# A change to a kernel

A Trainium2 kernel in raw Bass. Each change is traced through the code before it is run; then its result is given, and at the end why.

## The inputs

From the reference program:

~~~python
D_MODEL = 1024
BATCH = 1
SEQ = 512
DEPTH = 1
N_HEADS = 16
HEAD_DIM = 64
N_KV = 4
HPG = N_HEADS // N_KV
ATTN_DIM = N_HEADS * HEAD_DIM
KV_DIM = N_KV * HEAD_DIM
CMP_BLOCK = 32
CMP_STRIDE = 16
CMP_HIDDEN = 256
SEL_BLOCK = 64
N_SEL = 16
WINDOW = 512
Q_BLOCK = 128
FORCE_BONUS = 1e4
LRU_WIDTH = 1024
LRU_BLOCKS = 16
LRU_BW = LRU_WIDTH // LRU_BLOCKS
CONV_W = 4
LRU_C = 8.0
D_FF = -(-8 * D_MODEL // 768) * 256
IN_DIM = ATTN_DIM + 6 * KV_DIM + 3 * N_HEADS + 2 * LRU_WIDTH + 2 * D_MODEL
EPS = 1e-6
DEPTH_2 = 2
CHUNK = 64
QBLK = 128
POOL_WIDTH = D_MODEL
POOL_GROUPS = 4
POOL_GROUP = POOL_WIDTH // POOL_GROUPS
POOL_WINDOWS = (2, 4, 8, 16)
DIFF_QK_DIM = 128
DIFF_V_DIM = 2 * DIFF_QK_DIM
DIFF_HEADS = D_MODEL // DIFF_V_DIM
DIFF_QK_WIDTH = DIFF_HEADS * 2 * DIFF_QK_DIM
DIFF_V_WIDTH = DIFF_HEADS * DIFF_V_DIM
ROT_DIM = DIFF_QK_DIM // 4
ROPE_THETA = 500000.0
N_BRANCHES = 2
IN_WIDTH = POOL_WIDTH + 2 * DIFF_QK_WIDTH + DIFF_V_WIDTH + N_BRANCHES * D_MODEL
def setup_inputs(seed=0):
    out = dict(first_inputs(seed))
    for name, value in second_inputs(seed + 1).items():
        if name != "x":
            out[name + "_2"] = value
    return out
def setup_inputs(seed=0):
    import zlib
    import numpy as np
    out = dict(_drawn_inputs(seed))
    spreads = {}
    factors = {'norm1_g': 4.325,
     'q_norm_g': 8.0,
     'k_norm_g': 8.0,
     'cmp_pos_k': 8.0,
     'cmp_b1_k': 8.0,
     'cmp_b2_k': 21.795,
     'cmp_b1_v': 23.353,
     'cmp_b2_v': 8.0,
     'lru_ba': 8.0,
     'lru_bi': 8.0,
     'norm2_g': 3.099,
     'norm1_g_2': 2.991,
     'q_norm_g_2': 7.037,
     'k_norm_g_2': 6.734,
     'lam_k1_2': 3.096,
     'subln_g_2': 35.154,
     'pool_scale_2': 5.596,
     'norm2_g_2': 3.45}
    for name, (base, spread) in spreads.items():
        noise = np.random.default_rng([zlib.crc32(name.encode()), seed]).standard_normal(out[name].shape)
        drawn = base * np.exp(spread * noise) if base else spread * noise
        out[name] = __import__('jax').numpy.asarray(drawn.astype(out[name].dtype))
    for name, factor in factors.items():
        out[name] = (out[name] * factor).astype(out[name].dtype)
    return out
~~~

## The kernel

This version passes the check below. Parts that the changes do not touch are left out, as marked.

~~~python
from contextlib import ExitStack
import numpy as np
import concourse.bass as bass
from concourse import mybir
F32 = mybir.dt.float32
F32R = mybir.dt.float32r
ALU = mybir.AluOpType
ACT = mybir.ActivationFunctionType
AX = mybir.AxisListType
P = 128
T = 512
TT = T // P
# ... lines 13 to 25 left out
RAW, SPLIT = 4, 2
# ... lines 27 to 32 left out
C_KV, C_Q0, C_CK, C_Q1, C_CV, C_Q2, C_LRU, C_MIX, C_WO, C_GU, C_DN, C_B2 = np.cumsum(
# ... lines 34 to 116 left out
    at = CONST["edge"].start
# ... lines 118 to 125 left out
class Steps:
    def __init__(self, sem, names):
        self.sem, self.names = sem, {x: i for i, x in enumerate(names)}
    def at(self, n, name=None):
        return n * len(self.names) + (len(self.names) if name is None else self.names[name] + 1)
# ... lines 131 to 142 left out
def build(nc, a, out):
    with ExitStack() as ctx:
# ... lines 145 to 158 left out
        wraw = keep(RAW, KT * P)
# ... lines 160 to 226 left out
        pl.at = before_pair + 36352
# ... lines 228 to 231 left out
        pl.at = before_pair + 38400
# ... lines 233 to 265 left out
        qn = pl(2, T)
        rope = pl(2, 4 * ROT)
        tab = pl(2, TT, 2, ROT)
        rows2 = pl(2, 32)
        ctok = pl(16)
        before_pool2 = pl.at
        ur = pl(2, T + 16)
        ya, yb = pl(T + 16), pl(T + 16)
        assert base + pl.at <= con2_at - 2 * KT * P * 4
        pl = Plan(before_pool2)
        mg2 = pl(2, T)
        mt2 = pl(T)
        pl = Plan()
        yout = pl(TT, D)
        pl = Plan()
        hid = pl(2, FT, T, dt=F32R)
        hid_raw = place([FT, T], F32, base)
        gate2 = pl(2, T)
        sum2 = pl(2 * KT // 2 * P)
        assert base + pl.at <= con2_at - 2 * KT * P * 4
        pl = Plan(FT * T * 4)
        xe = pl(2, 3, KT // 2, T // 2, dt=F32R)
        wraw2 = pl(4, KT // 2 * 2 * P)
        sum1 = pl(KT // 2 * 2 * P)
        assert pl.at == 2 * FT * T * 4
        first_product, fifth_product = sq[:, 0, :], hid_raw[:, FT - 1, :]
        even2, odd_low, odd_high = sq[:, :, :].rearrange("p a t -> p (a t)"), sq[:, 1, T // 2:T], gate2[:, :, :].rearrange("p a t -> p (a t)")
        def pb(name, *shape):
            return ctx.enter_context(nc.psum_tensor(name, [P] + list(shape), F32))
        psA = pb("psA", 2, T)
        psB = pb("psB", 5, T)
        psO = pb("psO", T)
        psS, psT = psB[:, 0:2, :], psB[:, 2:5, :]
        def half(h):
            return wsp[:, h].rearrange("p h k n -> p h (k n)")
        def hidden_bank(kv, m):
# ... lines 302 to 307 stand in the diff
        def quad_raw(q):
            return (wraw2, wraw)[q % 2]
        def ring(i):
            return (psA[:, 0, :], psA[:, 1, :], psT[:, 1, :], psT[:, 2, :])[i % 4]
        def lru_ring(i):
            return (psA[:, 1, :], psA[:, 0, :], psT[:, 1, :], psT[:, 2, :])[i % 4]
        def pT2():
            return psB[:, 0:3, :].rearrange("p b t -> p (b t)")[:, 0:1280]
        ident, ones, blk = con[:, CONST["ident"]], con[:, CONST["ones"]], con[:, CONST["blk"]]
        wload = [sem(f"weights_loaded{s}") for s in range(RAW)]
        w_hi = steps("weights_hi", ["all"])
        w_lo = steps("weights_lo", ["all"])
        used = steps("chunk_used", ["all"])
        drained = steps("tile_drained", ["all"])
        x_in = [sem(f"x_loaded{q}") for q in range(4)]
        c_in = sem("constants_loaded")
        c2_in = sem("constants2_loaded")
        p_in = sem("parameters_loaded")
        g1_in = sem("first_gain_loaded")
        g_in = sem("small_weights_loaded")
        lw_in = sem("lru_weights_loaded")
        su_pe = steps("setup_transposed", ["one"])
        su_dve = steps("setup_vector", ["one"])
        res_act = steps("residual_scalar", ["hi", "square"])
        res_dve = steps("residual_vector", ["lo", "sum"])
        nm_pe = steps("norm_sums", ["sum"])
        nm_act = steps("norm_scalar", ["log", "root", "root2"])
        nm_dve = steps("norm_vector", ["newton", "scale", "zero"])
        hn_act = steps("headnorm_scalar", ["square", "log", "root", "root2", "hi0", "hi1"])
        hn_pe = steps("headnorm_sums", ["sum"])
        hn_dve = steps("headnorm_vector", ["newton", "scale", "apply", "lo0", "lo1"])
        cg_dve = steps("small_split_vector", ["gw_lo", "w2_lo0", "w2_lo1", "gates"])
        cg_hi = steps("small_split_scalar", ["gw", "w2"])
        cg_pe = steps("gate_products", ["gates", "transposed"])
        cg_act = steps("gate_sigmoid", ["all"])
        e_act = steps("blocks_scalar", ["hi", "even", "odd"])
# ... lines 344 to 384 left out
        ot_pe = steps("pair_output", ["all"])
        oh_act = steps("pair_output_hi", ["all"])
        ol_dve = steps("pair_output_lo", ["all"])
# ... lines 388 to 473 left out
        def _(sp):
            def load(c, s, parts, dst=None, settle=False, free=False):
# ... lines 476 to 479 left out
                slot = wraw[:, s, :].rearrange("p (k n) -> p k n", n=P)
                for lo, hi, src in parts:
                    sp.dma_start(slot[:, lo:hi, :] if dst is None else dst(slot, lo), src).then_inc(wload[s], 16)
# ... lines 483 to 570 left out
            def lru_load(c, parts, dst=None):
                load(C_LRU + c, c % RAW, parts, dst)
# ... lines 573 to 642 left out
        def _(pool):
            def split(c, rnd, s, w=None, back=SPLIT):
                pool.wait_ge(wload[s], rnd * 32 + 32)
                if back and (not isinstance(c, int) or c >= back):
                    pool.wait_ge(used.sem, used.at(c - back))
                if not isinstance(c, int):
                    settled(pool)
                w = half(s % SPLIT) if w is None else w
                nc.gpsimd.tensor_tensor(w[:, 0], wraw[:, s], ones[:, 0:1].broadcast_to([P, KT * P]), ALU.mult).then_inc(w_hi.sem, 1)
                pool.wait_ge(w_hi.sem, w_hi.at(c))
                nc.gpsimd.tensor_tensor(w[:, 1], wraw[:, s], hi_f(w[:, 0]), ALU.subtract).then_inc(w_lo.sem, 1)
# ... lines 654 to 656 left out
            for c in range(RAW, C_Q0):
                pool.wait_ge(w_hi.sem, w_hi.at(c))
                nc.gpsimd.tensor_tensor(half(c % SPLIT)[:, 1], wraw[:, c % RAW], hi_f(half(c % SPLIT)[:, 0]), ALU.subtract).then_inc(w_lo.sem, 1)
# ... lines 660 to 667 left out
            def query_lo(n, hd):
# ... lines 669 to 671 left out
                elif hd == 0:
# ... lines 673 to 710 left out
            pool.wait_ge(w_hi.sem, w_hi.at(C_Q2 - 1))
# ... lines 712 to 732 left out
            pool.wait_ge(w_hi.sem, w_hi.at(C_WO + 1))
            pool.wait_ge(w_lo.sem, w_lo.at(C_WO + 1))
            def quads(c, g, loads, stage, n):
# ... lines 736 to 757 left out
                def low(q, x):
                    at = place_of(q, x)
                    pool.wait_ge(w_hi.sem, w_hi.at(c + at))
# ... lines 761 to 780 left out
            with pool.Fori(0, LAYERS) as l:
                c0, r0 = l * C_LAYER + C_B2, l * (R_LAYER // RAW) + R_B2 // RAW
                pool.wait_ge(w_hi.sem, w_hi.at(c0 - 1))
# ... lines 784 to 790 left out
        def tail_pe(pe, chunk, free, proj, norm, split_by, c0, t0, src, ready, k, n, g, x0, stage, f0):
# ... lines 792 to 798 left out
            def product(q, x):
# ... lines 800 to 810 left out
                i.then_inc(used.sem, 1)
            for q in range(QUADS):
                for x in products_of(q):
                    if x == A11 and q:
                        pe.wait_ge(fs_dve.sem, fs_dve.at(g + (q - 1), "g1"))
                    elif x == A11:
                        pe.wait_ge(drained.sem, drained.at(t0 + 6))
                        pe.wait_ge(res_dve.sem, res_dve.at(n + 6, "lo"))
                    elif x == S1 and q:
                        pe.wait_ge(fs_dve.sem, fs_dve.at(g + (q - 1), "g2"))
                    elif x == S1:
                        pe.wait_ge(res_dve.sem, res_dve.at(n + 6))
                    elif x == S2 and q:
                        pe.wait_ge(fs_dve.sem, fs_dve.at(g + (q - 1), "h2"))
                    elif x == S2:
                        pe.wait_ge(res_dve.sem, res_dve.at(n + 7))
                    elif x == S4:
                        pe.wait_ge(fs_act.sem, fs_act.at(g + q, "fifth"))
                    elif x == A12:
# ... lines 830 to 832 left out
                    elif x == A22 and q:
                        pe.wait_ge(fs_dve.sem, fs_dve.at(g + (q - 1), "h1"))
                    elif x == S3:
# ... lines 836 to 840 left out
            def down(i, m, first):
                free(t1 + i * 2 + m)
                for q in range(3):
                    s = 3 * m + q
                    rows = min(KT, FT - q * KT)
                    def pairs(kt):
# ... lines 847 to 849 left out
                        elif kt % 2 == 0:
# ... lines 851 to 858 left out
        def attention_pe(pe, three, ahead, compress, hidden_transposes, second_layer, compressed_norm):
            mm = nc.tensor.matmul
            def query(n, kts):
# ... lines 862 to 869 left out
                if kts[-1] == KT - 1:
                    i.then_inc(used.sem, 1)
# ... lines 872 to 878 left out
            def scores(U, xs):
# ... lines 880 to 882 left out
                for x in xs:
# ... lines 884 to 886 left out
                    elif U:
# ... lines 888 to 900 left out
            def values(U):
                n, hd, br = U // 4, U % 4 // 2, U % 2
                if U % 4 == 1 and n:
                    pe.wait_ge(ol_dve.sem, ol_dve.at(n - 1))
                elif U:
# ... lines 906 to 982 left out
            def lru_first(kts):
                if kts[0] == 0:
                    pe.wait_ge(w_lo.sem, w_lo.at(C_LRU))
                    pe.wait_ge(cm_dve.sem, cm_dve.at(7, "add"))
                w = slots1[0]
                for kt in kts:
                    i = three(lru_ring(0), lambda h: w[:, h, kt * P:(kt + 1) * P], lambda h: xg[:, h, kt, :], kt == 0, kt == KT - 1, True)
                if kts[-1] == KT - 1:
                    i.then_inc(used.sem, 1)
# ... lines 992 to 1002 left out
        def _(pe):
            mm = nc.tensor.matmul
            def chunk(c, s, dst, rhs, kts=KT, first=True, last=True, ready=None, slot=None):
                pe.wait_ge(w_lo.sem, w_lo.at(c))
                w = half(s % SPLIT) if slot is None else slot
                for kt in range(kts):
                    if ready is not None:
# ... lines 1010 to 1013 left out
                i.then_inc(used.sem, 1)
# ... lines 1015 to 1127 left out
                pe.wait_ge(e_twice, 32)
                pe.wait_ge(po_dve.sem, po_dve.at(0))
            def compress(kv, s):
                if s == 0:
                    pe.wait_ge(vt_dve.sem, vt_dve.at(2 + kv))
                c = compression_chunk(kv, s)
                pe.wait_ge(w_lo.sem, w_lo.at(c))
                w = half(c % SPLIT)
                for k in range(4):
                    kt = 4 * s + k
                    e = (E1, E2)[kt // KT][kv]
                    i = three(psT[:, (2, 0)[kv], 0:HID], lambda h: e[:, h, kt % KT::8], lambda h: w[:, h, k * HID:(k + 1) * HID],
                              kt == 0, kt == 15)
                i.then_inc(used.sem, 1)
            def hidden_transposes(kv):
                pe.wait_ge(hr_dve.sem, hr_dve.at(kv))
                pe.wait_ge(cg_act.sem, cg_act.at(0))
                for m in range(2):
                    i = nc.tensor.transpose(hidden_bank(kv, m), hraw[:, kv, m * P:(m + 1) * P], ident)
                i.then_inc(ht_pe.sem, 1)
            def second_layer(kv):
                pe.wait_ge(drained.sem, drained.at(T_CMP + 2 * kv + 1))
                if kv == 0:
                    for kt in range(2):
                        i = three(psT[:, 1, 0:P], lambda h: w2[:, 0, h, kt, :], lambda h: hidr[:, 0, h, kt, :], kt == 0, kt == 1)
                else:
                    for g in range(GROUPS):
                        for kt in range(2):
                            i = three(psT[0:32, 0, 256 + g * HD:256 + (g + 1) * HD],
                                      lambda h: hidr[:, 1, h, kt, 32 * g:32 * g + 32],
                                      lambda h: w2[:, 1, h, kt, 0:HD], kt == 0, kt == 1)
                i.then_inc(kv_pe.sem, 1)
            def compressed_norm():
                pe.wait_ge(hn_dve.sem, hn_dve.at(3, "newton"))
                headnorm(4, blk, P, hraw[:, 0, 0:P])
            pair_output = attention_pe(pe, three, ahead, compress, hidden_transposes, second_layer, compressed_norm)
# ... lines 1164 to 1170 stand in the diff
                    i = three(lru_ring(c), lambda h: w[:, h, kt * P:(kt + 1) * P], lambda h: rhs(h, kt), kt == 0, kt == KT - 1, True)
                i.then_inc(used.sem, 1)
            def lru_products(m):
                pe.wait_ge(lf_dve.sem, lf_dve.at(m, "w1"))
                for w in range(2):
                    i = three(psS[:, w, :], lambda h: bd[:, h, w, :], lambda h: xcr[:, h, :], True, True)
                i.then_inc(lr_pe.sem, 1)
            for m in range(KT):
                for x in range(3):
                    if m or x:
                        lru_proj(4 * m + x)
                    if m == 0 and x == 1:
# ... lines 1183 to 1188 stand in the diff
            lru_proj(lru_gate(0))
            lru_proj(lru_gate(1))
            pe.wait_ge(lb_dve.sem, lb_dve.at(KT - 2))
            for m in range(KT):
                lru_proj(lru_out(m), lambda h, kt: lruT[:, h, kt, :], None if m else KT - 1)
                if m + 2 < KT:
                    lru_proj(lru_gate(m + 2))
            tail_pe(pe, chunk, free, proj, norm, split_by, C_WO, T_WO, attnT, split_by(mx_dve, 0), 1, 8, 0, 0, 0, 0)
            with pe.Fori(0, LAYERS) as l:
                c0, t0 = l * C_LAYER + C_B2, l * T_LAYER + T_B2
                n0 = l * HEADS2
                def take(i):
                    if i < 2:
                        pe.wait_ge(drained.sem, drained.at(t0 + (i - 2)))
                    elif i >= 4:
                        pe.wait_ge(drained.sem, drained.at(t0 + (i - 4)))
                def weights(c):
                    pe.wait_ge(w_lo.sem, w_lo.at(c0 + c))
                    return slots2[c % 3]
                def rows(x, n, j, kts=range(4), ready=None):
                    c, t = CHUNK2[x, n, j], TILE2[x, n]
                    if kts[0] == 0:
                        weights(c)
                        if j == 0:
                            take(t)
                            take(t + 1)
                    w = slots2[c % 3]
                    for k in kts:
                        kt = 4 * j + k
                        if ready is not None:
                            ready(kt)
                        for q in range(TT):
                            for m, (xh, wh) in enumerate(((0, 0), (0, 1), (1, 0))):
                                i = mm(ring(t + q // 2)[:, q % 2 * V2:(q % 2 + 1) * V2], xg[:, xh, kt, q * P:(q + 1) * P],
                                       w[:, wh, k * V2:(k + 1) * V2], start=kt == 0 and q % 2 == 0 and m == 0,
                                       stop=kt == KT - 1 and q % 2 == 1 and m == 2, skip_group_check=True)
                    if kts[-1] == 3:
                        i.then_inc(used.sem, 1)
                def columns(key, kts=range(KT)):
# ... lines 1228 to 1234 left out
                    if kts[-1] == KT - 1:
                        i.then_inc(used.sem, 1)
                def pool_products(g):
# ... lines 1238 to 1245 left out
                    i.then_inc(used.sem, 1)
# ... lines 1247 to 1337 left out
        def _(dve):
# ... lines 1339 to 1344 left out
            def drain(c, t, s, dst):
                dve.wait_ge(used.sem, used.at(c))
# ... lines 1347 to 1349 left out
            def residual(n, m, s, gain, add, c=None):
                x = xT[:, :, :].rearrange("p k t -> p (k t)")[:, bass.ds(m * T, T)]
                g2 = flat(xg)
                if add:
                    dve.wait_ge(used.sem, used.at(c))
# ... lines 1355 to 1358 left out
                if add is False and n:
# ... lines 1360 to 1445 left out
            def softplus():
                dve.wait_ge(sp_act.sem, 1)
                link(v.tensor_scalar(f1, z, 2.0, None, ALU.add))
                link(v.reciprocal(f2, f1))
                link(v.tensor_tensor(f1, z, f2, ALU.mult))
                link(v.tensor_tensor(f2, f1, f1, ALU.mult))
                link(v.tensor_scalar(f3, f2, 1.0 / 19, None, ALU.mult))
                for odd in (17, 15, 13, 11, 9, 7, 5, 3):
                    link(v.scalar_tensor_tensor(f3, f3, 1.0 / odd, f2, ALU.add, ALU.mult))
                link(v.scalar_tensor_tensor(f3, f3, 1.0, f1, ALU.add, ALU.mult))
                link(v.tensor_scalar(f1, lam, -8.0, 0.0, ALU.mult, ALU.max))
                link(v.scalar_tensor_tensor(small[:, 0:8], f3, 16.0, f1, ALU.mult, ALU.add))
                link(v.tensor_scalar(small[:, 8:16], small[:, 0:8], -1.0, None, ALU.mult))
# ... lines 1459 to 1462 left out
            def hidden_raw(kv):
                dve.wait_ge(used.sem, used.at(compression_chunk(kv, 3)))
# ... lines 1465 to 1497 left out
            def block_weight_lo(c):
                if c == C_CK:
                    dve.wait_ge(w_lo.sem, w_lo.at(C_Q0))
                dve.wait_ge(w_hi.sem, w_hi.at(c))
                w = half(c % SPLIT)
                v.tensor_tensor(w[:, 1], wraw[:, c % RAW], hi_f(w[:, 0]), ALU.subtract).then_inc(w_lo.sem, 1)
# ... lines 1504 to 1573 left out
            def out_lo(n):
                dve.wait_ge(oh_act.sem, oh_act.at(n))
                v.tensor_tensor(attnT[:, 1, n, :], psO[:, :], hi_f(attnT[:, 0, n, :]), ALU.subtract).then_inc(ol_dve.sem, 1)
# ... lines 1577 to 1612 left out
            block_weight_lo(C + 7)
            maxima(0, (0, 1))
            block_weight_lo(C + 8)
            maxima(0, (2, 3))
            dve.wait_ge(kv_pe.sem, kv_pe.at(0, "k"))
            v.tensor_scalar(kcraw[:, :], psT[:, 1, 0:P], pcol("b2k"), None, ALU.add).then_inc(kv_dve.sem, 1)
            hidden_raw(1)
            hidden_bias(2)
            hidden_bias(3)
            hidden_lo(2)
            hidden_lo(3)
            maxima(1, (0, 1))
            dve.wait_ge(kv_pe.sem, kv_pe.at(0, "v"))
            v.tensor_tensor(vcraw[0:32], psT[0:32, 0, 256:512].rearrange("p (g d) -> p g d", d=HD),
                            b2v[0:32, :].unsqueeze(1).broadcast_to([32, GROUPS, HD]), ALU.add).then_inc(kv_dve.sem, 1)
            maxima(1, (2, 3))
            dve.wait_ge(kv_dve.sem, kv_dve.at(0, "v"))
            dve.wait_ge(pad_dve.sem, pad_dve.at(0, "vc"))
            def diagonal(h, b):
                return vc[32 * b:32 * b + 32, h, :, b * HD:(b + 1) * HD]
            for b in range(2):
                v.tensor_copy(diagonal(0, b), vcraw[0:32, b::2, :]).then_inc(kv_dve.sem, 1)
            for b in range(2):
                dve.wait_ge(kv_dve.sem, kv_dve.at(0, f"v_hi{b}"))
                if b:
                    v.tensor_copy(vcraw2[32:64], vcraw[0:32]).then_inc(kv_dve.sem, 1)
                    dve.wait_ge(kv_dve.sem, kv_dve.at(0, "v_moved"))
                src = (vcraw, vcraw2)[b][32 * b:32 * b + 32, b::2, :]
                v.tensor_tensor(diagonal(1, b), src, hi_f(diagonal(0, b)), ALU.subtract).then_inc(kv_dve.sem, 1)
            for hd in range(2):
                v.memset(PTc[hd][HD:P, :].bitcast(F32), 0.0).then_inc(pad_dve.sem, 1)
            dve.wait_ge(ql_pool.sem, ql_pool.at(0))
            low = slice(HD, P)
            headnorm(4, kcraw[:, :], pcol("kg", 0), [("hi1", low, cols, kc[low, cols], kc[low, cols])
                                                     for cols in (slice(0, HD), slice(HD, P))], HD, P)
            def weight_lo1(c):
# ... lines 1649 to 1655 stand in the diff
                unit(U, [], [], [(c_biased, n)] + [(query_newton, n + 1)] * (not last))
                unit(U + 1, [(c_maxima, n)] + [(query_apply, n + 1)] * (not last), [(out_lo, n - 1)] * (0 < n < 6), [(weight_lo1, 0)] * last, [(out_lo, n - 1)] * (n >= 6))
# ... lines 1658 to 1663 stand in the diff
            dve.wait_ge(lw_dve.sem, lw_dve.at(0))
            def col(name, i):
                return par[:, bass.ds(i + PAR[name].start, 1)]
            def lru_drain(c, dst):
                dve.wait_ge(used.sem, used.at(C_LRU + c))
                v.scalar_tensor_tensor(dst, lru_ring(c), -0.5, c_rs[:, :], ALU.mult, ALU.mult).then_inc(drained.sem, 1)
            def lru_taps(m):
                def own(name):
                    dve.wait_ge(lf_dve.sem, lf_dve.at(m, name))
                if m:
                    dve.wait_ge(lf_dve.sem, lf_dve.at(m - 1))
                    dve.wait_ge(lb_dve.sem, lb_dve.at(m - 1, "ix"))
                lru_drain(4 * m, lx[:, 3:T + 3])
                dve.wait_ge(drained.sem, drained.at(T_LRU + 4 * m))
                v.tensor_scalar(xc[:, :], lx[:, 3:T + 3], pcol("cw", m + 3 * KT), pcol("cb", m), ALU.mult, ALU.add).then_inc(lf_dve.sem, 1)
                for k in range(3):
                    own(f"tap{k}")
                    v.scalar_tensor_tensor(xc[:, :], lx[:, 2 - k:T + 2 - k], pcol("cw", m + (2 - k) * KT), xc[:, :],
                                           ALU.mult, ALU.add).then_inc(lf_dve.sem, 1)
            def lru_lo(m):
                dve.wait_ge(lf_act.sem, lf_act.at(m, "hi"))
                v.tensor_tensor(xcr[:, 1], xc[:, :], hi_f(xcr[:, 0]), ALU.subtract).then_inc(lf_dve.sem, 1)
                dve.wait_ge(lw_in, 32)
                for b in range(2):
                    rows = slice(b * HD, (b + 1) * HD)
                    dve.wait_ge(lf_act.sem, lf_act.at(m, f"w{b}"))
                    v.tensor_tensor(bd[rows, 1, :, rows], lruw[rows, :, m, :], hi_f(bd[rows, 0, :, rows]), ALU.subtract).then_inc(lf_dve.sem, 1)
            def lru_mix(m):
                dve.wait_ge(used.sem, used.at(C_LRU + 4 * m + 3))
                dve.wait_ge(lb_act.sem, lb_act.at(m, "gate"))
                v.tensor_tensor(mixT[:, m, :], mg, lru_ring(4 * m + 3), ALU.mult).then_inc(drained.sem, 1)
            def lru_own(m, name):
                dve.wait_ge(lb_dve.sem, lb_dve.at(m, name))
            def lru_ratio(m):
                dve.wait_ge(lb_act.sem, lb_act.at(m, "i"))
                v.tensor_tensor(i_[:, :], i_[:, :], xc[:, :], ALU.mult).then_inc(lb_dve.sem, 1)
                dve.wait_ge(lb_act.sem, lb_act.at(m, "square"))
                if m:
                    lru_own(m - 1, "out_lo")
                v.scalar_tensor_tensor(u_[:, :], psT[:, 0, :], 1.0, t_[:, :], ALU.add, ALU.mult).then_inc(lb_dve.sem, 1)
            def lru_scan(m):
                dve.wait_ge(lb_act.sem, lb_act.at(m, "root"))
                lru_own(m, "ix")
                v.tensor_tensor(u_[:, :], t_[:, :], i_[:, :], ALU.mult).then_inc(lb_dve.sem, 1)
                lru_own(m, "b")
                v.tensor_tensor_scan(i_[:, :], a_[:, :], u_[:, :], 0.0, ALU.mult, ALU.add).then_inc(lb_dve.sem, 1)
            def lru_output(m):
                lru_own(m, "scan")
                dve.wait_ge(lf_act.sem, lf_act.at(m, "gelu"))
                v.tensor_tensor(u_[:, :], i_[:, :], gl[m % 2], ALU.mult).then_inc(lb_dve.sem, 1)
# ... lines 1714 to 1734 stand in the diff
                if m:
                    lru_output_lo(m - 1)
                weight_lo1(4 * m + 5)
            m = KT - 1
            lru_mix(m)
            weight_lo1(4 * m + 6)
            lru_ratio(m)
            dve.wait_ge(drained.sem, drained.at(T_LRU + 4 * m + 3))
            lru_drain(lru_gate(0), sq[:, 0, :])
            weight_lo1(4 * m + 7)
            lru_scan(m)
            lru_drain(lru_gate(1), sq[:, 1, :])
            weight_lo1(4 * m + 8)
            lru_output(m)
            lru_own(m, "out")
            link(v.memset(acc[:, :], 0.0))
            lru_output_lo(m)
            weight_lo1(4 * m + 9)
            for m in range(KT):
                dve.wait_ge(used.sem, used.at(C_LRU + lru_out(m)))
                dve.wait_ge(mg_act.sem, mg_act.at(m))
                v.tensor_tensor(gl[1], sq[:, m % 2, :], lru_ring(lru_out(m)), ALU.mult).then_inc(drained.sem, 1)
                dve.wait_ge(drained.sem, drained.at(T_LRU + lru_out(m)))
                if m + 2 < KT:
                    lru_drain(lru_gate(m + 2), sq[:, m % 2, :])
                if m:
                    dve.wait_ge(mx_dve.sem, mx_dve.at(m - 1))
                v.tensor_tensor(xc[:, :], gl[1], mixT[:, m, :], ALU.add).then_inc(mx_dve.sem, 1)
                if m + 2 < KT:
                    weight_lo1(lru_gate(m + 2) + 3)
                dve.wait_ge(mh_act.sem, mh_act.at(m))
                v.tensor_tensor(attnT[:, 1, m, :], xc[:, :], hi_f(attnT[:, 0, m, :]), ALU.subtract).then_inc(mx_dve.sem, 1)
                if m + 2 < KT:
                    weight_lo1(lru_out(m + 1) + 3)
            def tail_dve(c0, t0, k, n, of, gain1):
                other = xg[:, :, :, :].rearrange("p h k t -> p h (k t)").rearrange("p h (u j t) -> p h u j t", u=4, j=KT // 2)
                half_t = T // 2
                c1 = c0 + 8
                def added(m):
                    dve.wait_ge(used.sem, used.at(c0 + m))
# ... lines 1775 to 1797 left out
                def out_lo(w):
                    dve.wait_ge(w_hi.sem, w_hi.at(c0 + w))
                    v.tensor_tensor(slots_wo[w][:, 1], wraw[:, w % RAW], hi_f(slots_wo[w][:, 0]), ALU.subtract).then_inc(w_lo.sem, 1)
                def down_lo(d):
                    dve.wait_ge(w_hi.sem, w_hi.at(c2 + d))
                    w = slots2[d % 3]
                    v.tensor_tensor(w[:, 1], wraw[:, d % RAW], hi_f(w[:, 0]), ALU.subtract).then_inc(w_lo.sem, 1)
                def lo(q, x):
# ... lines 1806 to 1808 left out
                    dve.wait_ge(w_hi.sem, w_hi.at(c1 + at))
# ... lines 1810 to 1827 left out
                def middle_sum(q):
                    dve.wait_ge(used.sem, used.at(c1 + place_of(q, S2)))
                    dve.wait_ge(fs_act.sem, fs_act.at(g + q, "first"))
                    step(v.tensor_tensor(n_b[:, :], psA[:, 1, :], first_product, ALU.add))
                def gate_high(q):
                    dve.wait_ge(used.sem, used.at(c1 + place_of(q, S4)))
# ... lines 1834 to 1839 left out
                def gate_low(q):
                    dve.wait_ge(used.sem, used.at(c1 + place_of(q, A12)))
                    step(v.scalar_tensor_tensor(halves(gate2, 0), pairs(psA[:, 0, :]), -0.5, scale(0), ALU.mult, ALU.mult))
                def up(q):
                    dve.wait_ge(used.sem, used.at(c1 + place_of(q, S3)))
# ... lines 1845 to 1859 left out
                def down_residual(m):
                    s = m % 2
                    dve.wait_ge(used.sem, used.at(c2 + (3 * m + 2)))
# ... lines 1863 to 1956 left out
            def weight_lo(c0, c):
                if c == 3:
                    dve.wait_ge(w_lo.sem, w_lo.at(c0 + 2))
                dve.wait_ge(w_hi.sem, w_hi.at(c0 + c))
                w = slots2[c % 3] if c < L_WO else slots_wo[c - L_WO]
                v.tensor_tensor(w[:, 1], wraw[:, c % RAW], hi_f(w[:, 0]), ALU.subtract).then_inc(w_lo.sem, 1)
# ... lines 1963 to 2053 left out
            with dve.Fori(0, LAYERS) as l:
# ... lines 2055 to 2070 left out
                def ring_drain(key, dst):
                    dve.wait_ge(used.sem, used.at(c0 + CHUNK2[key]))
# ... lines 2073 to 2075 left out
                def pool2(m):
# ... lines 2077 to 2090 left out
                    elif m == 0:
                        dve.wait_ge(nm_dve.sem, nm_dve.at(l * 2 + 2))
                    elif m > 2:
# ... lines 2094 to 2098 left out
                def pools(g):
                    dve.wait_ge(used.sem, used.at(c0 + CHUNK2["p", g]))
# ... lines 2101 to 2230 left out
        def _(act):
# ... lines 2232 to 2244 left out
            def residual(n, t, m, s, gain):
                x = xT[:, :, :].rearrange("p k t -> p (k t)")[:, bass.ds(m * T, T)]
                act.wait_ge(drained.sem, drained.at(t))
                ac(flat(xg)[:, 0, bass.ds(m * T, T)], x, ACT.Copy, scale=gain).then_inc(res_act.sem, 1)
# ... lines 2249 to 2256 left out
            def headroots(n, his, dim, w=T):
# ... lines 2258 to 2260 left out
                for half, dst in enumerate(his):
                    ac(dst, h_t[half * HD:(half + 1) * HD, 0:w], ACT.Copy).then_inc(hn_act.sem, 1)
# ... lines 2263 to 2268 left out
            def blocks(n):
# ... lines 2270 to 2274 left out
                ac(Et[:, 0], kvraw[:, n, :], ACT.Copy).then_inc(e_act.sem, 1)
                act.wait_ge(e_dve.sem, e_dve.at(n, "lo"))
                for odd in range(2):
                    ac(E1[kv][odd * HD:(odd + 1) * HD, :, bass.ds(2 * x * T // 2, T // 2)], hi_f(Et[0:HD, :, odd::2]), ACT.Copy).then_inc(e_act.sem, 1)
            def small_highs():
                act.wait_ge(g_in, G_DMAS * 16)
                ac(gw[:, 0], gwraw[:, :, :], ACT.Copy).then_inc(cg_hi.sem, 1)
                ac(w2[:, :, 0], w2raw[:, :, :, :], ACT.Copy).then_inc(cg_hi.sem, 1)
# ... lines 2283 to 2286 left out
            def weight_hi0(c):
                if c == RAW:
                    act.wait_ge(w_hi.sem, w_hi.at(RAW - 1))
                if c == C_CK:
                    act.wait_ge(w_hi.sem, w_hi.at(C_Q0))
                act.wait_ge(wload[c % RAW], c // RAW * 32 + 32)
                act.wait_ge(used.sem, used.at(c - 2))
                ac(half(c % SPLIT)[:, 0], wraw[:, c % RAW], ACT.Copy).then_inc(w_hi.sem, 1)
# ... lines 2295 to 2301 left out
            def value_hi(n):
                br, x = n // 2, n % 2
                act.wait_ge(vt_pe.sem, vt_pe.at(n))
                ac(vtok[:, br, :, x, :, 0, :], psT[:, n % 3, :].rearrange("p (k g d) -> p k g d", g=2, d=HD), ACT.Copy).then_inc(vt_act.sem, 1)
# ... lines 2306 to 2308 left out
            def hidden(n):
# ... lines 2310 to 2315 left out
                ac(hidr[:, kv, 0, m], hidc[:, m, :], ACT.Copy).then_inc(ch_act.sem, 1)
# ... lines 2317 to 2324 left out
            def query_hi(n, hd):
# ... lines 2326 to 2330 left out
                ac(query_pair(n, hd)[rows, 0, :], h_t[rows, :], ACT.Copy).then_inc(qi_act.sem, 1)
# ... lines 2332 to 2340 left out
            def hi(U):
# ... lines 2342 to 2344 left out
                ac(PT[:, 0, :], psT[:, :, :].rearrange("p b t -> p (b t)")[:, 0:1280], ACT.Copy).then_inc(uh_act.sem, 1)
# ... lines 2346 to 2349 left out
            def c_hi(n):
                act.wait_ge(ct_pe.sem, ct_pe.at(n))
                ac(PTc[0][0:HD, :], psA[0:HD, (n + 1) % 2, :], ACT.Copy).then_inc(ch_act2.sem, 1)
            def out_hi(n):
                act.wait_ge(ot_pe.sem, ot_pe.at(n))
                ac(attnT[:, 0, n, :], psO[:, :], ACT.Copy).then_inc(oh_act.sem, 1)
# ... lines 2356 to 2373 left out
            value_hi(1)
            key_square(2)
            weight_hi0(11)
            key_norm(2)
            key_square(3)
            key_norm(3)
            C = C_CK
            weight_hi0(C)
            weight_hi0(C + 1)
            query_square(0)
            value_hi(2)
            value_hi(3)
            weight_hi0(C + 2)
            query_roots(0)
            weight_hi0(C + 3)
            weight_hi0(C + 4)
            query_hi(0, 0)
            query_hi(0, 1)
            weight_hi0(C + 5)
            gate_sigmoid()
            weight_hi0(C + 6)
            hidden(0)
            hidden(1)
            weight_hi0(C + 7)
            query_square(1)
            weight_hi0(C + 8)
            act.wait_ge(kv_dve.sem, kv_dve.at(0, "k"))
            headsquare(kcraw[:, :], hraw[:, 0, 0:P])
            hidden(2)
            hidden(3)
            logexp()
            exps(0, (3, 2))
            exps(0, (1, 0))
            headroots(4, [kc[0:HD, :], kc[HD:P, :]], HD, P)
            exps(1)
            def weight_hi1(c):
# ... lines 2410 to 2418 stand in the diff
                if last:
                    weight_hi1(0)
                else:
                    query_roots(n + 1)
                exps(U + 2)
                if last:
                    weight_hi1(1)
                if not last:
                    query_hi(n + 1, 0)
                hi(U + 1)
                if n:
                    out_hi(n - 1)
                exps(U + 3)
                if not last:
                    query_hi(n + 1, 1)
                c_exps(n)
                hi(U + 2)
                if not last:
                    exps(U + 4)
                hi(U + 3)
                if n < 6:
                    query_square(n + 2)
# ... lines 2441 to 2446 stand in the diff
                act.dma_start(lruw[:, w, :, :], a[name][0].rearrange("(m b) k j -> (b k) m j", b=2)).then_inc(lw_in, 16)
            act.wait_ge(lw_dve.sem, lw_dve.at(0))
            def col(name, i):
                return par[:, bass.ds(i + PAR[name].start, 1)]
            def lru_inputs(m):
                def step(i):
                    i.then_inc(lf_act.sem, 1)
                act.wait_ge(lf_dve.sem, lf_dve.at(m, "tap3"))
                step(ac(xcr[:, 0], xc[:, :], ACT.Copy))
                act.wait_ge(lw_in, 32)
                for b in range(2):
                    rows = slice(b * HD, (b + 1) * HD)
                    step(ac(bd[rows, 0, :, rows], lruw[rows, :, m, :], ACT.Copy))
            def lru_gelu(m):
                act.wait_ge(drained.sem, drained.at(T_LRU + 4 * m + 1))
                ac(gl[m % 2], gl[m % 2], ACT.Gelu_apprx_tanh).then_inc(lf_act.sem, 1)
            def lru_step(i):
                i.then_inc(lb_act.sem, 1)
            def lru_gated(m):
                act.wait_ge(drained.sem, drained.at(T_LRU + 4 * m + 2))
                lru_step(ac(mg, mg, ACT.Sigmoid))
            def lru_rates(m):
                act.wait_ge(lr_pe.sem, lr_pe.at(m))
                lru_step(ac(psO[:, :], psS[:, 0, :], ACT.Sigmoid, bias=pcol("ba", m)))
                lru_step(ac(i_[:, :], psS[:, 1, :], ACT.Sigmoid, bias=pcol("bi", m)))
                act.wait_ge(lb_act.sem, lb_act.at(m, "r"))
                lru_step(ac(t_[:, :], psO[:, :], ACT.Tanh, scale=small[:, m:m + 1]))
                lru_step(ac(a_[:, :], psO[:, :], ACT.Exp, scale=small[:, m + 8:m + 9]))
                act.wait_ge(lb_act.sem, lb_act.at(m, "a"))
                lru_step(ac(psT[:, 0, :], a_[:, :], ACT.Square))
            def lru_root(m):
                act.wait_ge(lb_dve.sem, lb_dve.at(m, "ratio"))
                lru_step(ac(t_[:, :], u_[:, :], ACT.Sqrt))
# ... lines 2480 to 2496 stand in the diff
                weight_hi1(4 * m + 5)
            def mix_gate(m):
                act.wait_ge(drained.sem, drained.at(T_LRU + lru_gate(m)))
                ac(sq[:, m % 2, :], sq[:, m % 2, :], ACT.Sigmoid).then_inc(mg_act.sem, 1)
            m = KT - 1
            lru_gated(m)
            weight_hi1(4 * m + 6)
            lru_rates(m)
            weight_hi1(4 * m + 7)
            lru_root(m)
            weight_hi1(4 * m + 8)
            lru_output_hi(m)
            mix_gate(0)
            mix_gate(1)
            weight_hi1(4 * m + 9)
            for m in range(KT):
                if m + 2 < KT:
                    weight_hi1(lru_gate(m + 2) + 3)
                act.wait_ge(mx_dve.sem, mx_dve.at(m, "sum"))
                ac(attnT[:, 0, m, :], xc[:, :], ACT.Copy).then_inc(mh_act.sem, 1)
                if m + 2 < KT:
                    mix_gate(m + 2)
                    weight_hi1(lru_out(m + 1) + 3)
            act.dma_start(con2[:, :], a["const"][:, CONST_2:CONST_N]).then_inc(c2_in, 16)
            def tail_act(c0, r0, t0, k, n, g, x0, loads, gain2, gain1):
                other = xg[:, :, :, :].rearrange("p h k t -> p h (k t)").rearrange("p h (u j t) -> p h u j t", u=4, j=KT // 2)
                half_t = T // 2
                c1 = c0 + 8
                def even_operands(j):
                    m = 2 * j
                    act.wait_ge(drained.sem, drained.at(t0 + m))
                    if j:
                        act.wait_ge(xo_dve.sem, xo_dve.at(x0 + j - 1))
                    ac(even2[:, 0:T + half_t].rearrange("p (u t) -> p u t", t=half_t)[:, 0:3:2, :], xT[:, m, :].rearrange("p (u t) -> p u t", u=2),
                       ACT.Copy, scale=gain2(m)).then_inc(res_act.sem, 1)
                    ac(psT[:, 1, :], xT[:, m, :], ACT.Square).then_inc(res_act.sem, 1)
                    act.wait_ge(xo_dve.sem, xo_dve.at(x0 + j, "t1"))
                    ac(xe[:, 0, 0:2, j, :], even2[:, 0:T].rearrange("p (u t) -> p u t", u=2), ACT.Copy).then_inc(xo_act.sem, 1)
                def odd_operands(j):
# ... lines 2536 to 2539 left out
                    ac(odd_low, xT[:, m, 0:half_t], ACT.Copy, scale=gain2(m)).then_inc(xo_act.sem, 1)
                    ac(odd_high[:, 0:half_t], xT[:, m, half_t:T], ACT.Copy, scale=gain2(m)).then_inc(res_act.sem, 1)
                    act.wait_ge(xo_act.sem, xo_act.at(x0 + j, "low"))
                    ac(xe[:, 0, 2, j, :], odd_low, ACT.Copy).then_inc(xo_act.sem, 1)
                    ac(psT[:, 2, :], xT[:, m, :], ACT.Square).then_inc(res_act.sem, 1)
                    act.wait_ge(xo_dve.sem, xo_dve.at(x0 + j, "t3"))
                    ac(other[:, 0, :, j, :], odd_high.rearrange("p (u t) -> p u t", u=4), ACT.Copy).then_inc(xo_act.sem, 1)
                def out_hi(w):
                    act.wait_ge(wload[w % RAW], (r0 + w // RAW) * 32 + 32)
                    act.wait_ge(used.sem, used.at(c0 + (w - (2 if w < 4 else 3))))
                    ac(slots_wo[w][:, 0], wraw[:, w % RAW], ACT.Copy).then_inc(w_hi.sem, 1)
                def down_hi(d):
                    act.wait_ge(wload[d % RAW], (r0 + (2 + d // RAW)) * 32 + 32)
                    act.wait_ge(used.sem, used.at(c2 + (d - 3)))
                    ac(slots2[d % 3][:, 0], wraw[:, d % RAW], ACT.Copy).then_inc(w_hi.sem, 1)
                def hi(c):
# ... lines 2556 to 2563 left out
                    act.wait_ge(used.sem, used.at(c1 + (c - 3)))
                    raw = quad_raw(q)
                    src = {A11: raw[:, 0], S1: sum1, A12: raw[:, 1], S4: sum1, S2: sum2, A22: raw[:, 3], S3: raw[:, 2]}[x]
                    ac(quad_slot(c)[:, 0], src[:, :], ACT.Copy).then_inc(w_hi.sem, 1)
# ... lines 2568 to 2571 left out
                    elif q:
                        act.wait_ge(w_lo.sem, w_lo.at(c1 + place_of(q - 1, S3)))
                    ac(psS[:, :, :].rearrange("p b t -> p (b t)"), src[:, :], ACT.Copy).then_inc(wc_act.sem, 1)
                def first(q):
                    act.wait_ge(used.sem, used.at(c1 + place_of(q, A11)))
                    if q:
                        act.wait_ge(fs_dve.sem, fs_dve.at(g + (q - 1), "c22"))
                    ac(first_product, psA[:, 0, :], ACT.Copy).then_inc(fs_act.sem, 1)
                def fifth(q):
                    act.wait_ge(used.sem, used.at(c1 + place_of(q, S1)))
                    if q:
                        act.wait_ge(fs_dve.sem, fs_dve.at(g + (q - 1), "c22"))
                    ac(fifth_product, psT[:, 1, :], ACT.Copy).then_inc(fs_act.sem, 1)
# ... lines 2585 to 2587 left out
                def hidden_hi(i):
                    if i < 6:
                        act.wait_ge(used.sem, used.at(c1 + place_of(QUADS - 1, (A11, S1, A12)[i % 3])))
                    elif i < QUADS - 1:
                        act.wait_ge(w_lo.sem, w_lo.at(c1 + SEVEN * QUADS - 1))
                    act.wait_ge(fs_dve.sem, fs_dve.at(g + i))
                    ac(hid[:, 1, 2 * i:2 * i + 2, :], hid_raw[:, 2 * i:2 * i + 2, :], ACT.Copy).then_inc(fh_act.sem, 1)
# ... lines 2595 to 2645 left out
            def weight_hi(c0, r0, c):
                if c == 3:
                    act.wait_ge(w_hi.sem, w_hi.at(c0 + 2))
                act.wait_ge(wload[c % RAW], (r0 + c // RAW) * 32 + 32)
                act.wait_ge(used.sem, used.at(c0 + (c - 3)))
                w = slots2[c % 3] if c < L_WO else slots_wo[c - L_WO]
                ac(w[:, 0], wraw[:, c % RAW], ACT.Copy).then_inc(w_hi.sem, 1)
            def squares2(c0, n, h, x):
                act.wait_ge(used.sem, used.at(c0 + CHUNK2[x, h, 1]))
# ... lines 2655 to 2664 left out
            def hi2(n, x, b):
                j = "qk".index(x)
                act.wait_ge(qt_pe.sem, qt_pe.at(n * 4 + (2 * j + b)))
                ac(qk2[:, 2 * j:2 * j + 2, 0, b * V2:(b + 1) * V2], psO[:, :].rearrange("p (c d) -> p c d", d=V2),
                   ACT.Copy, scale=lay[:, PAR2[x + "g"]]).then_inc(qh_act.sem, 1)
            def values2(c0, n, h):
                act.wait_ge(used.sem, used.at(c0 + CHUNK2["v", h, 1]))
                for q in range(TT):
                    ac(vtok2[:, 0, q, :], ring(TILE2["v", h] + q // 2)[:, q % 2 * V2:(q % 2 + 1) * V2], ACT.Copy,
# ... lines 2674 to 2681 left out
            def split2(n):
                act.wait_ge(a2_pe.sem, a2_pe.at(n, "t"))
                ac(PT2[:, 0, :], pT2(), ACT.Copy).then_inc(a2_act.sem, 1)
            def outsquares2(n):
                act.wait_ge(a2_pe.sem, a2_pe.at(n, "v"))
                for d in range(2):
                    ac(os2[:, d, :], psS[:, d, :], ACT.Copy).then_inc(a2_act.sem, 1)
# ... lines 2689 to 2692 left out
            with act.Fori(0, LAYERS) as l:
# ... lines 2694 to 2699 left out
                def pooled(m):
                    act.wait_ge(up_dve.sem, up_dve.at(l, f"mean{m}"))
                    ac(mix2[:, 0, m], n_b[:, :], ACT.Copy).then_inc(up_act.sem, 1)
# ... lines 2703 to 2768 left out
                def merged(m):
                    act.wait_ge(m2_dve.sem, m2_dve.at(l * KT + m, "sum"))
                    ac(mix2[:, 0, m, :], mt2[:, :], ACT.Copy).then_inc(m2_act.sem, 1)
# ... lines 2772 to 2798 left out
            for t in range(TT):
                act.wait_ge(ou_pe.sem, ou_pe.at(t))
                ac(yout[:, t, :], (psT, psS)[t % 2][:, 0:2, :].rearrange("p b d -> p (b d)"), ACT.Copy).then_inc(ou_act.sem, 1)
# ... lines 2802 to 2815 left out
~~~

## The check

Each version is built for the chip and then run in the instruction-level simulator with its race detector on. The run must end, and the outputs must be finite and agree with the reference within bounds. A version can fail by a data race, a semaphore race, a deadlock, NaN or inf, wrong values, a read of memory that it has not written, or a refusal by the build. The simulator fills memory that was never written with NaN and refuses most reads of bytes that still belong to an earlier tile.

## Change 1, to the kernel above

~~~diff
--- before.py
+++ after.py
@@ -302,6 +302,10 @@
             return (psT[:, 1, 2 * P:4 * P], psT[:, 2, 0:2 * P])[kv][:, m * P:(m + 1) * P]
         slots2 = [extra[:, :, :], half(0), half(1)]
         slots1 = [half(0), half(1), extra[:, :, :]]
+        def lru_slot(c):
+            return (c + (c >= 2) + (c >= 38) + (c >= 42)) % 3
+        def lru_before(c):
+            return max((b for b in range(c) if lru_slot(b) == lru_slot(c)), default=None)
         slots_wo = [slots1[w] for w in (0, 1, 0, 1, 2, 0, 1, 2)]
         def quad_slot(c):
             return slots1[c % 3]
@@ -1164,7 +1168,7 @@
             def lru_proj(c, rhs=rhs_x, last=None):
                 pe.wait_ge(w_lo.sem, w_lo.at(C_LRU + c))
                 pe.wait_ge(drained.sem, drained.at(T_LRU + c - 4))
-                w = slots1[c % 3]
+                w = slots1[lru_slot(c)]
                 for kt in range(KT):
                     if last is not None and kt == KT - 1:
                         pe.wait_ge(lb_dve.sem, lb_dve.at(last))
@@ -1183,6 +1187,8 @@
                         pair_output(7)
                 if m == KT - 1:
                     lru_products(m)
+                if m == 0:
+                    pe.wait_ge(ol_dve.sem, ol_dve.at(7))
                 lru_proj(4 * m + 3, lambda h, kt: attnT[:, h, kt, :])
                 if m < KT - 1:
                     lru_products(m)
@@ -1649,7 +1655,7 @@
                 if c == 0:
                     dve.wait_ge(w_lo.sem, w_lo.at(C_LRU - 1))
                 dve.wait_ge(w_hi.sem, w_hi.at(C_LRU + c))
-                w = slots1[c % 3]
+                w = slots1[lru_slot(c)]
                 v.tensor_tensor(w[:, 1], wraw[:, c % RAW], hi_f(w[:, 0]), ALU.subtract).then_inc(w_lo.sem, 1)
             for n in range(8):
                 U, last = 4 * n, n == 7
@@ -1658,6 +1664,8 @@
                 unit(U + 2, [], [], [(c_sums, n)] + [(weight_lo1, 1)] * last)
                 unit(U + 3, [], [(query, n + 2)] * (n < 6), [(c_lo, n)])
             scaled(31)
+            weight_lo1(2)
+            weight_lo1(3)
             out_lo(7)
             v.memset(bd[:, :, :, :].bitcast(F32), 0.0).then_inc(lw_dve.sem, 1)
             v.memset(lx[:, 0:3], 0.0).then_inc(lw_dve.sem, 1)
@@ -1714,21 +1722,20 @@
             def lru_output_lo(m):
                 dve.wait_ge(lb_act.sem, lb_act.at(m, "out_hi"))
                 v.tensor_tensor(lruT[:, 1, m, :], u_[:, :], hi_f(lruT[:, 0, m, :]), ALU.subtract).then_inc(lb_dve.sem, 1)
-            weight_lo1(2)
             for m in range(KT):
                 if m:
                     lru_mix(m - 1)
                     weight_lo1(4 * m + 2)
                     lru_ratio(m - 1)
                 lru_taps(m)
-                weight_lo1(4 * m + 3)
-                if m == 0:
-                    softplus()
                 if m:
+                    weight_lo1(4 * m + 3)
                     lru_scan(m - 1)
                 lru_drain(4 * m + 1, gl[m % 2])
                 lru_lo(m)
                 weight_lo1(4 * m + 4)
+                if m == 0:
+                    softplus()
                 if m:
                     lru_output(m - 1)
                 lru_drain(4 * m + 2, mg)
@@ -2410,9 +2417,11 @@
                 if c == 0:
                     act.wait_ge(w_hi.sem, w_hi.at(C_LRU - 1))
                 act.wait_ge(wload[c % RAW], (C_LRU + c) // RAW * 32 + 32)
-                if c != 2:
-                    act.wait_ge(used.sem, used.at(C_LRU + c - (2 if c < 2 else 3)))
-                ac(slots1[c % 3][:, 0], wraw[:, c % RAW], ACT.Copy).then_inc(w_hi.sem, 1)
+                if c < 2:
+                    act.wait_ge(used.sem, used.at(C_LRU + c - 2))
+                elif lru_before(c) is not None:
+                    act.wait_ge(used.sem, used.at(C_LRU + lru_before(c)))
+                ac(slots1[lru_slot(c)][:, 0], wraw[:, c % RAW], ACT.Copy).then_inc(w_hi.sem, 1)
             for n in range(8):
                 U, last = 4 * n, n == 7
                 hi(U)
@@ -2441,6 +2450,8 @@
                 c_hi(n)
                 if not last:
                     exps(U + 5)
+            weight_hi1(2)
+            weight_hi1(3)
             out_hi(7)
             act.wait_ge(ol_dve.sem, ol_dve.at(7))
             for w, name in enumerate(("lru_wa", "lru_wi")):
@@ -2480,17 +2491,18 @@
             def lru_output_hi(m):
                 act.wait_ge(lb_dve.sem, lb_dve.at(m, "out"))
                 lru_step(ac(lruT[:, 0, m, :], u_[:, :], ACT.Copy))
-            weight_hi1(2)
+            weight_hi1(4)
             for m in range(KT):
                 if m:
                     lru_gated(m - 1)
                     weight_hi1(4 * m + 2)
                     lru_rates(m - 1)
-                weight_hi1(4 * m + 3)
                 if m:
+                    weight_hi1(4 * m + 3)
                     lru_root(m - 1)
                 lru_inputs(m)
-                weight_hi1(4 * m + 4)
+                if m:
+                    weight_hi1(4 * m + 4)
                 lru_gelu(m)
                 if m:
                     lru_output_hi(m - 1)
~~~

### Trace

1. The hunks.
- New `lru_slot(c)`: index into `slots1 = [half(0), half(1), extra]`; `lru_before(c)`: the previous chunk in the same slot, or `None`.
- PE `lru_proj` reads `slots1[lru_slot(c)]`; waits on `w_lo`, `drained`.
- PE gains `pe.wait_ge(ol_dve.sem, ol_dve.at(7))` before chunk 3, which reads `attnT`.
- DVE `weight_lo1` writes `slots1[lru_slot(c)][:, 1]`.
- DVE `weight_lo1(2)`, `weight_lo1(3)` move before `out_lo(7)`; `w_hi`, `w_lo`, `wraw`.
- DVE loop: `softplus()` moves behind `weight_lo1(4)`; `small`, `f1..f3`.
- ACT `weight_hi1` waits on `used` for `lru_before(c)`, writes the new slot.
- ACT `weight_hi1(2)`, `weight_hi1(3)` move before `out_hi(7)`.
- ACT `weight_hi1(4)` moves before the loop.

2. Slot map. KT is 8 (D 1024 / P 128). `lru_slot`: 0→0, 1→1, 2→0, 3→1, 4→2, 5→0, 6→1, 7→2; 37→38%3=2, 38→40%3=1, 39→2, 40→0, 41→1, 42→45%3=0, 43→1, 44→2, 45→0, 46→1, 47→2. `lru_before`: 2→0, 3→1, 4→None, 5→2, 6→3, 7→4, 38→36, 39→37, 40→35, 41→38, 42→40, 43→41, 44→39, 45→42, 47→44. The chunk count is 32 + 8 gates + 8 outs = 48. `lru_first` reads `slots1[0]`, which equals `lru_slot(0)`. From 42 on the shift is 3, so 45, 46, 47 sit in slots 0, 1, 2 as before and the hand-over to `slots_wo` meets the same last users.

3. Slot reuse. ACT overwrites the high half only after `used.at(C_LRU + lru_before(c))`, the increment on the last matmul of the slot's previous chunk; the Trainium skill, TensorE: Matmul & The Clock Gate, states that matmuls complete in program order. DVE writes the low half after `w_hi.at(C_LRU + c)`, so it inherits that wait. The `used` count assumes PE consumes chunks in index order. The order on PE is gate(0), gate(1), out(0), gate(2), out(1), and the DVE calls `lru_gate(m + 2) + 3` then `lru_out(m + 1) + 3` after chunk 37 give gate(2)=35, out(1)=36, consecutive. The order holds.

4. Counter order. ACT increments `w_hi` for 0, 1, 2, 3, 4, then m=0: 5; m=1: 6, 7, 8, 9; m=7: 30..33; then 34..37, 38..47. DVE increments `w_lo` for 0, 1, 2, 3, then m=0: 4, 5; m=1: 6..9. Each counter has one producer here and no index is skipped or doubled.

5. Does the early `weight_hi1(2)` or `weight_hi1(3)` block on something behind it? `weight_hi1(2)` needs `used.at(C_LRU)`, from `lru_first`, which waits for `w_lo.at(C_LRU)` and `cm_dve.at(7, "add")`, both inside the DVE unit loop. `weight_hi1(3)` needs `used.at(C_LRU + 1)`. PE order is `lru_proj(1)`, `pair_output(7)`, `lru_proj(2)`, then the new wait. `lru_proj(1)` needs `w_lo.at(C_LRU + 1)`, given in unit 30, and `drained.at(T_LRU - 3)`, an attention-phase tile. It stands before `pair_output(7)`, so chunk 1 ends without `out_hi(7)`. The place of `lru_first` inside `attention_pe` is left out. On DVE, `scaled(31)` precedes `weight_lo1(2)`, so `pair_output(7)` is not held by the moved lines. Then `out_hi(7)` gets `ot_pe.at(7)`, `out_lo(7)` gets `oh_act.at(7)`. No cycle appears in the printed lines. The loads of chunks 2 and 3 use `wraw` slots 2 and 3; the slot-free wait of `load` is left out.

6. The `attnT` read by chunk 3. Before, `w_lo.at(C_LRU + 3)` came after `out_lo(7)` on DVE and covered it. Now `weight_lo1(3)` precedes `out_lo(7)`, so that cover is gone. The added `pe.wait_ge(ol_dve.sem, ol_dve.at(7))` restores it for `attnT[:, 1, 7]`, and through `oh_act.at(7)` in `out_lo` for `attnT[:, 0, 7]`.

7. PSUM for chunk 2. `lru_ring(2)` is `psT[:, 1, :]`. Before, `w_lo.at(C_LRU + 2)` came after `scaled(31)` and `out_lo(7)`. Now it comes after `scaled(31)` only. `out_lo(7)` reads `psO`, a different bank. The ACT reader `hi(31)` of `psT` precedes `weight_hi1(2)`, and `values(31)` and `pair_output(7)` precede `lru_proj(2)` on PE. Chunk 3 writes `psT[:, 2, :]` after `ol_dve.at(7)`. No new bank is exposed.

8. First write of `extra`. Before, `weight_hi1(2)` wrote it, with no `used` wait, after `act.wait_ge(ol_dve.sem, ol_dve.at(7))` and `lw_dve.at(0)`. Now chunks 2 and 3 go to `half(0)` and `half(1)`, and chunk 4 is the first in `extra`. `weight_hi1(4)` stands behind the same two waits, so whatever attention buffer shares those bytes has been released by `ol_dve.at(7)`, which follows `pair_output(7)`. The placement of `extra` is left out.

9. Loop trip m=0. DVE: `lru_taps(0)` (used 0), `lru_drain(1)`, `lru_lo(0)` needs `lf_act "hi"` from `lru_inputs(0)`. ACT reaches it after `weight_hi1(4)`, which needs only the load of chunk 4 into `wraw` slot 0, whose previous chunk 0 was split long before. `weight_hi1(5)` needs used 2, free of loop work. `lru_products(0)` needs `lf_dve "w1"`. Closed.

10. `softplus()`. It writes `small[:, 0:16]`, read by ACT in `lru_rates(0)` as scale. Is the read ordered after the write now that `lru_lo(0)` precedes `softplus`, so `lr_pe.at(0)` no longer covers it? `lru_rates(0)` follows `lru_gated(0)`, which waits `drained.at(T_LRU + 2)`. That increment is on `lru_drain(2, mg)`, after `softplus()` on DVE, and each softplus instruction is wrapped in `link`, whose body is left out. The chain runs through `lru_gated`. Do `f1..f3` overlap `xc`, `gl`, `bd` or `xcr`? Their placement is left out; `xc` was already live at the old position, and the printed lines show no alias with the others.

11. Middle and late trips. For c from 5 to 37 `lru_before(c)` is c−3, the old wait. The tighter waits are 38→36, 39→37, 42→40, 43→41. Tail m=0 on ACT: `weight_hi1(38)` needs used 36 = out(1) and stands before `mh_act` of m=0. Chunk 35, gate(2), needs `w_lo` 35 and `drained.at(T_LRU + 31)`. Chunk 36 needs `w_lo` 36, given before the tail loop, and `drained.at(T_LRU + 32)`, the drain of gate(0), also before. `weight_hi1(39)` needs used 37: `w_lo` 37 and drain 33, both before the loop. m=2: gate(4)=39, `weight_hi1(42)` needs used 40: `w_lo` 40 is given in DVE trip m=1, drain 36 is out(1) at the head of trip m=1. `weight_hi1(43)` needs used 41: `w_lo` 41 at the end of trip m=1, drain 37 in trip m=1. All precede the DVE waits on `w_hi` 42 and 43 in trip m=2. No cycle forms.

12. Slot clash at the jumps. Chunk 38 overwrites slot 1 (chunk 36) after used 36; chunk 37 stays in slot 2 until `weight_hi1(39)` sees used 37; chunk 42 overwrites slot 0 after used 40; chunk 44 takes slot 2 after used 39. All three engines call the same `lru_slot`, so values match. Engines, shapes and space are unchanged.

13. Weighing. No fault certain on any schedule was found. The riskiest new access is chunk 3's read of `attnT[:, :, 7]`, closed by `pe.wait_ge(ol_dve.sem, ol_dve.at(7))`; next is the read of `small`, closed through `drained.at(T_LRU + 2)`. The remaining doubt lies in left-out lines: `load`, the position of `lru_first`, the scratch of `softplus`. The version is expected to pass.

Verdict before the run: it passes the check (chance of passing: 77 in 100).

### Result

The version passed the check. It also gave the right result on a Trainium2 chip.

## Why change 1 passed

A near version failed with a data race:

~~~text
RaceCondition: Single-core race (core 0)
READ(b17_65) without proper synchronization with prior op WRITE(b17_65) which is Activation instruction #332, but this READ is only synchronized with Activation instructions through #331.
Prior Instruction I-22154 : ACT Activation wait:S[pair_output]>=8 out=[dt.float32r@b17_65_set+3584:[[8192, 128], [1, 512]]] in=[dt.float32@psO_set:[[512, 128], [1, 512]], 0, 1, 0] func=ActivationFunctionType.Copy  update:S[pair_output_hi]++1
[cut]
~~~

From that version to this one:

~~~diff
--- before.py
+++ after.py
@@ -1188,4 +1188,6 @@
                 if m == KT - 1:
                     lru_products(m)
+                if m == 0:
+                    pe.wait_ge(ol_dve.sem, ol_dve.at(7))
                 lru_proj(4 * m + 3, lambda h, kt: attnT[:, h, kt, :])
                 if m < KT - 1:
~~~

The weakest place was the projection of chunk 3, `lru_proj(4 * m + 3, lambda h, kt: attnT[:, h, kt, :])` at `m == 0`, which reads both halves of `attnT` for all eight tiles.

In the earlier kernel, `weight_lo1(3)` came after `out_lo(7)` on the vector engine. The wait `w_lo.at(C_LRU + c)` in `lru_proj` therefore covered tile 7. The change moves `weight_hi1(3)` and `weight_lo1(3)` ahead of `out_hi(7)` and `out_lo(7)`, and that cover is lost.

The line `pe.wait_ge(ol_dve.sem, ol_dve.at(7))` restores it. `out_lo(7)` increments `ol_dve` on its write of the low half, and it first waits on `oh_act.at(7)`, which covers the high half.

The near version lacks only this wait. Its message names the prior write I-22154: a Copy out of `psO` that waits for `pair_output` to reach 8 and increments `pair_output_hi`. That is `out_hi(7)`, since `ot_pe.at(7)` is 8. The reader is synchronized through Activation #331 and the write is #332, which fits a wait that reaches only `weight_hi1(3)`. The reading instruction is cut from the message. The one added wait stands on the tensor engine just before chunk 3, and the only other printed reader of that high half at this point, `out_lo(7)`, waits on `oh_act.at(7)`; that leaves the matmuls of chunk 3.

The deciding rule comes from the Trainium skill, Trainium Architecture — The Big Picture: engines run independently and are ordered only through semaphores.

The trace in hindsight. Step 6 decided it: it found the lost cover of `attnT` tile 7 and the wait that restores it, the pair the near version's message points to. Step 4 miscounts the tail: the last loop calls `weight_hi1` twice in each of six trips (`m + 2 < KT`), so after 37 the indices run 38..49, not 38..47. Indices 48 and 49 get `lru_slot` 0 and 1, the same slots as under `c % 3`, so the miscount did not change the verdict. Steps 5, 8 and 10 rested on left-out lines: `load`, the place of `lru_first`, the placement of `extra`, the body of `link` and the scratch of `softplus`. Steps 3 and 11 inferred `lru_gate` and `lru_out` from the order of calls, because their definitions are left out. The pass with the race detector, and the right result on the chip, settle these doubts for this version as run.

To carry over. When a producer step is moved earlier in an engine's stream, list every write it now precedes, and check each consumer whose wait on that step's semaphore also covered those writes by position. Each such read has to be ordered after the real write again, for example by a wait on the semaphore of the real writer, or of an engine that has itself waited for that writer, as `ol_dve.at(7)` does here for the high half.
